# A change to a kernel

A Trainium2 kernel in Tile. Each change is traced through the code before it is run; then its result is given, and at the end why.

## The inputs

From the reference program:

~~~python
D_MODEL = 2048
BATCH = 1
SEQ = 256
DEPTH = 2
GRID_W = 64
CTX_LEN = 256
HEAD_DIM = 128
N_Q_HEADS = 8
N_KV_HEADS = 2
Q_PER_KV = N_Q_HEADS // N_KV_HEADS
ATTN_W = N_Q_HEADS * HEAD_DIM
KV_W = N_KV_HEADS * HEAD_DIM
Q_BLOCK = 128
ATTN_SCALE = HEAD_DIM ** -0.5
ROPE_THETA = 10000.0
AXIS_DIM = HEAD_DIM // 2
N_FREQ = AXIS_DIM // 2
CONV_CH = 1024
CONV_WIDTH = 31
CHUNK = 128
SGU_W = D_MODEL
SGU_GROUPS = 8
SGU_GW = SGU_W // SGU_GROUPS
EV_SPLITS = [KV_W, 2 * KV_W, 2 * KV_W + ATTN_W, 2 * KV_W + 2 * ATTN_W,
             2 * KV_W + 2 * ATTN_W + 2 * CONV_CH]
EV_IN = 2 * KV_W + 2 * ATTN_W + 3 * CONV_CH
EV_MIX = ATTN_W + CONV_CH
OD_IN = 3 * SGU_W
N_EVEN = (DEPTH + 1) // 2
N_ODD = DEPTH // 2
EPS = 1e-6
_first_inputs = first_inputs
_narrow_inputs = first_inputs
DEPTH_2 = 1
ATTN_HEADS = 8
ATTN_HEAD_DIM = 128
ATTN_WIDTH = ATTN_HEADS * ATTN_HEAD_DIM
SSM_WIDTH = D_MODEL // 4
SSM_GROUP = 16
SSM_GROUPS = SSM_WIDTH // SSM_GROUP
SSM_STATE = 64
DT_MIN = 1e-3
def setup_inputs(seed=0):
    out = dict(first_inputs(seed))
    for name, value in second_inputs(seed + 1).items():
        if name != "x":
            out[name + "_2"] = value
    return out
def setup_inputs(seed=0):
    import zlib
    import numpy as np
    out = dict(_drawn_inputs(seed))
    spreads = {}
    factors = {'b_ada_2': 8.0,
     'norm1_w_2': 8.0,
     'b_forget_2': 8.0,
     'q_norm_w_2': 8.0,
     'k_norm_w_2': 8.0,
     'ssm_A_re_2': 64.0,
     'ssm_A_im_2': 64.0,
     'ssm_log_dt_2': 64.0,
     'ssm_B_re_2': 64.0,
     'ssm_B_im_2': 64.0,
     'ssm_C_re_2': 64.0,
     'ssm_C_im_2': 64.0,
     'ssm_D_2': 8.0,
     'w_glu_2': 8.0,
     'b_glu_2': 8.0,
     'w_ssm_up_2': 3.148,
     'norm2_w_2': 8.0,
     'w_peer_q_2': 4.836,
     'peer_sub_keys_2': 4.858,
     'peer_u_2': 5.439,
     'peer_v_2': 4.847}
    for name, (base, spread) in spreads.items():
        noise = np.random.default_rng([zlib.crc32(name.encode()), seed]).standard_normal(out[name].shape)
        drawn = base * np.exp(spread * noise) if base else spread * noise
        out[name] = __import__('jax').numpy.asarray(drawn.astype(out[name].dtype))
    for name, factor in factors.items():
        out[name] = (out[name] * factor).astype(out[name].dtype)
    return out
~~~

## The kernel

This version passes the check below. Parts that the changes do not touch are left out, as marked.

~~~python
import math
from collections import deque
from contextlib import ExitStack
import numpy as np
import concourse.bass as bass
import concourse.tile as tile
from concourse import mybir
F32 = mybir.dt.float32
F32R = mybir.dt.float32r
I32 = mybir.dt.int32
U32 = mybir.dt.uint32
AF = mybir.ActivationFunctionType
ALU = mybir.AluOpType
AX = mybir.AxisListType
PSUM = bass.MemoryType.PSUM
DRAM = bass.MemoryType.DRAM
D = 2048
# ... lines 18 to 38 left out
    at, out = 0, []
# ... lines 40 to 44 left out
    return np.ascontiguousarray(np.concatenate(out, axis=1))
# ... lines 46 to 61 left out
    at, out = 0, []
# ... lines 63 to 67 left out
    rope = np.stack([cos, sin], 0).reshape(2, 2, 128, 128).transpose(2, 0, 1, 3)
# ... lines 69 to 71 left out
def layout(inp):
# ... lines 73 to 111 left out
    k, q, za, glu, zb = w[:, :512], w[:, 512:1536], w[:, 1536:2560], w[:, 2560:4608], w[:, 4608:]
# ... lines 113 to 126 left out
    a["pu"] = _blocks(f["peer_u_2"][0].T)
# ... lines 128 to 133 stand in the diff
        for g in gs:
            for kc in kcs:
                p.append(("w", name, g, kc))
    def ada(kind, l, v):
        return [(kind, l, v, k) for k in range(NK)]
# ... lines 139 to 150 stand in the diff
    p = _mix(p, n, side, 48)
# ... lines 152 to 169 left out
def _mix(p, start, side, span):
    head, tail = p[:start], p[start:]
    out, done = [], 0
    for i, it in enumerate(tail):
        out.append(it)
        want = min(len(side), -(-(i + 1) * len(side) // span))
        out += side[done:want]
# ... lines 177 to 182 stand in the diff
        self.hi, self.lo = hi, lo
    def h(self, kt):
        return self.hi[kt // 4][:, kt % 4, :]
    def l(self, kt):
# ... lines 187 to 193 stand in the diff
        except StopIteration:
            self.done = True
            return None
class K:
    def __init__(self, tc, ins, out, dbg=None, stages=("1", "2", "3", "4")):
        self.tc, self.nc, self.ins, self.out, self.dbg, self.stages = tc, tc.nc, ins, out, dbg, stages
        self.threads = []
        self.keep = {}
    def ar(self, name, dtype=F32, shape=(128, 4, 256)):
        return self.arena.tile(list(shape), dtype, name=name, tag="p4", bufs=NAR)
    def ms(self, name, shape=(128, 512)):
        return self.psm.tile(list(shape), F32, name=name, tag="ms", bufs=4)
    def acc(self, name, shape=(128, 4, 256)):
        return self.psa.tile(list(shape), F32, name=name, tag="acc", bufs=2)
    def sm(self, name, shape, dtype=F32, bufs=2):
        return self.small.tile(list(shape), dtype, name=name, tag=name + "x".join(map(str, shape[1:])), bufs=bufs)
# ... lines 210 to 217 left out
    def issue(self):
        while self.issued < len(self.plan) and self.issued - self.prepped + sum(r[2] is None for r in self.ready) < RAW:
            it = self.plan[self.issued]
            t = self.wr.tile([128, 2048], F32, name="raw", tag="raw", bufs=RAW)
            if it[0] == "w":
                src = self.ins[it[1]][it[2], it[3]]
            else:
                src = self.ins["ada%d" % it[1]][it[3] * 128:(it[3] + 1) * 128, it[2] * 2048:(it[2] + 1) * 2048]
            self.nc.sync.dma_start(t, src)
            self.raws.append(t)
# ... lines 228 to 250 stand in the diff
                self.prep()
# ... lines 252 to 278 stand in the diff
            for t in list(self.threads):
# ... lines 280 to 317 stand in the diff
        if k == 0:
            self.keep["adaps", l, v] = self.ms("adaps")
        ps = self.keep["adaps", l, v]
        c = self.silc[l]
        for q in range(4):
            w = self.silcc[:, k, :] if l == 0 and v < 2 else c[:, k, 0:1].to_broadcast([128, 32])
            nc.tensor.matmul(ps[32 * q:32 * q + 32, :], w, raw[:, q * 512:(q + 1) * 512],
                             start=(k == 0), stop=(k == NK - 1))
        if k == NK - 1:
            sb = self.ar("adasb")
# ... lines 328 to 341 stand in the diff
        pt = self.ms("adapt", (128, 4, 128))
        for b in range(4):
            nc.tensor.transpose(pt[:, b, :], sb.rearrange("p a b -> p (a b)")[:, b * 128:(b + 1) * 128], self.cst("ident"))
        bias = self.col("ada_b%d" % l)[:, v * 16:(v + 1) * 16].rearrange("p (q b) -> p q b", b=4)
        for j in range(2 if (l == 0 and v < 2) else 1):
            m = self.mods[l, v, j]
            nc.vector.tensor_add(m.rearrange("p (q b) -> p q b", b=4),
                                 pt.rearrange("p b (q j) -> p q b j", q=4)[:, :, :, 16 * j], bias)
            self.mod_done(l, v, j)
        yield 0.2
    def ada_d(self, it, raw):
        nc = self.nc
        _, l, v, k = it
        if k == 0:
            self.keep["adaacc", l, v] = (self.ar("adaacc"), self.ar("adaacc"))
        accs = self.keep["adaacc", l, v]
        c = self.silc[l]
        for j in range(2):
            o = accs[j].rearrange("p a b -> p (a b)")
            if k == 0:
                nc.vector.tensor_scalar(o, raw[:, j * 1024:(j + 1) * 1024], c[:, k, 0:1], None, op0=ALU.mult)
            else:
                nc.vector.scalar_tensor_tensor(o, raw[:, j * 1024:(j + 1) * 1024], c[:, k, 0:1], o, op0=ALU.mult, op1=ALU.add)
        if k == NK - 1:
            self.add_first(self.ada_d_end(l, v, accs))
# ... lines 367 to 372 stand in the diff
                             self.ones[:, 0:1], start=(b == 0), stop=True, skip_group_check=True)
        nc.vector.tensor_add(self.mods[l, v, 0], pt, self.col("ada_b%d" % l)[:, v * 16:(v + 1) * 16])
        self.mod_done(l, v, 0)
        yield 0.2
    def mod_done(self, l, v, j):
        scales = {(0, 1): "ng0", (1, 1): "ng1", (2, 1): "n1", (2, 4): "n2"}
        if (l, v) in scales:
            g = self.col(scales[l, v])
            m = self.mods[l, v, j]
            self.nc.vector.scalar_tensor_tensor(m, m, 1.0, g, op0=ALU.add, op1=ALU.mult)
# ... lines 383 to 403 stand in the diff
        if scale is None:
            nc.scalar.activation(sq, xg, AF.Square)
# ... lines 406 to 430 stand in the diff
        self.nc.scalar.activation(h, m, AF.Copy)
        self.nc.vector.tensor_sub(l, m, h.bitcast(F32))
        return h, l
    def begin(self, es):
# ... lines 435 to 437 left out
        self.small = pool("small")
        self.wr, self.wh, self.wl = pool("wr"), pool("wh"), pool("wl")
# ... lines 440 to 443 left out
        es.enter_context(tc.manual_schedule())
# ... lines 445 to 451 stand in the diff
        nc.gpsimd.dma_start(self.pk, self.ins["pk"])
        nc.gpsimd.dma_start(self.sc, self.ins["sc"])
        self.ones = self.consts.tile([128, 128], F32, name="ones")
        nc.vector.memset(self.ones, 1.0)
        self.silc = {}
        self.mods, self.modok = {}, set()
        nmod = {0: [(0, 0), (0, 1), (1, 0), (1, 1), (2, 0)], 1: [(v, 0) for v in range(3)], 2: [(v, 0) for v in range(6)]}
        for l in range(3):
            for v, j in nmod[l]:
                self.mods[l, v, j] = self.consts.tile([128, 16], F32, name=f"mod{l}{v}{j}")
# ... lines 462 to 470 left out
    def cut(self, plan):
# ... lines 472 to 476 left out
        for it in plan:
            if it[0] == "w":
                if it[1] in w:
                    keep.append(it)
# ... lines 481 to 491 stand in the diff
        if self.dbg is not None and name in self.dbg:
            self.nc.gpsimd.dma_start(self.dbg[name], ap)
    def dump_x(self, name):
        if self.dbg is not None and name in self.dbg:
            for g in range(4):
# ... lines 497 to 514 stand in the diff
            assert self.prepped > n
    def headnorm(self, ps, nh, gains, rope, dests, name):
# ... lines 517 to 519 left out
        b = self.ar(name + "b")
# ... lines 521 to 536 stand in the diff
                S = gains[1][:, s, None, :].to_broadcast([128, nh, 128])
                bh = bv[:, s, :].rearrange("p (h d) -> p h d", d=128)
# ... lines 539 to 560 left out
    def rope_tables(self):
# ... lines 562 to 567 left out
        tb = self.ar("ropeg")
        tv = tb.rearrange("p a b -> p (a b)").rearrange("p (w c s d) -> p w c s d", w=2, c=2, s=2)
        for w in range(2):
            g = gr[:, w * 128:(w + 1) * 128]
            for c in range(2):
                nc.vector.tensor_mul(tv[:, w, c], rv[:, c], g[:, None, :].to_broadcast([128, 2, 128]))
# ... lines 574 to 596 stand in the diff
            yp = self.ar("ypad", F32, (128, 2, 256 + 2 * PAD))
            nc.vector.memset(yp[:, :, 0:PAD], 0.0)
# ... lines 599 to 604 stand in the diff
        px = self.acc("kv", (128, 2, 512))
# ... lines 606 to 611 left out
        nc.gpsimd.dma_start(gk, self.ins["rows"][0:1, 128:256].partition_broadcast(128))
# ... lines 613 to 629 stand in the diff
            t = self.ar("szb")
# ... lines 631 to 645 left out
    def wait_plan(self, *keys):
        self.wait_mod(*keys) if any(k not in self.modok for k in keys) else None
    def out_proj(self, name, act, gate, nstat=1, scale=None):
        nc = self.nc
        if nstat == 2:
            both = self.ms("ss", (128, 2, 256))
            self.ss = [both[:, 0, :], both[:, 1, :]]
        else:
            self.ss = [self.ms("ss", (128, 256))]
        for g in range(4):
            ps = self.gemm(name, g, range(4), act)
            for a in range(4):
# ... lines 658 to 666 stand in the diff
                nc.scalar.activation(sq, self.x[g], AF.Square)
# ... lines 668 to 675 stand in the diff
        for c in range(2):
# ... lines 677 to 682 left out
            for t in range(1, CONV_W):
                nc.vector.scalar_tensor_tensor(o, yp[:, c, t:t + 256], w(t), o, op0=ALU.mult, op1=ALU.add)
# ... lines 685 to 715 stand in the diff
                ch = 4 * i + a
                nc.scalar.activation(t[:, a, :], t[:, a, :], AF.Silu, bias=self.col("elb", ch), scale=self.col("elg", ch))
            yield 1.2
        for i, t in enumerate(acc):
            nc.vector.tensor_mul(t, t, szb[i])
            mix.hi[2 + i], mix.lo[2 + i] = self.split(t, "mix")
            yield 2.3
    def attn0(self, h, q, kT, V, out, deps):
        nc = self.nc
        while any(not t.done for t in deps):
            yield "n"
        kv = h // 4
        P = self.ar("P", F32, (128, 2, 512))
        for s in range(2):
            ps = self.ms("S")
            nc.tensor.matmul(ps, q[:, s * 128:(s + 1) * 128], kT[:, kv, :], start=True, stop=True)
            mx = self.sm("mx", (128, 1), bufs=12)
            nc.vector.tensor_reduce(mx, ps, axis=AX.X, op=ALU.max, negate=True)
            nc.vector.tensor_scalar(mx, mx, ATTN_SCALE, None, op0=ALU.mult)
            sm = self.sm("sm", (128, 1), bufs=12)
            nc.scalar.activation(P[:, s, :], ps, AF.Exp, bias=mx, scale=ATTN_SCALE, accum_out=sm)
            nc.vector.reciprocal(sm, sm)
            nc.scalar.activation(P[:, s, :], P[:, s, :], AF.Copy, scale=sm)
        yield 1.6
        yield "n"
        PT = self.ar("PT")
        for k2 in range(2):
            pt = self.ms("PTp", (128, 2, 256))
            for k in range(2):
                for s in range(2):
                    kt = 2 * k2 + k
                    nc.tensor.transpose(pt[:, k, s * 128:(s + 1) * 128], P[:, s, kt * 128:(kt + 1) * 128], self.cst("ident"))
            nc.scalar.activation(PT[:, 2 * k2:2 * k2 + 2, :], pt, AF.Copy)
        yield "n"
        po = self.ms("po", (128, 256))
        for kt in range(4):
            nc.tensor.matmul(po, V[:, kt, kv * 128:(kv + 1) * 128], PT[:, kt, :], start=(kt == 0), stop=(kt == 3))
        nc.scalar.activation(out, po, AF.Copy)
        yield 0.1
    def layer1(self):
# ... lines 756 to 775 left out
        ts = []
# ... lines 777 to 788 left out
    def sgu_ln(self, v, vs):
# ... lines 790 to 795 left out
        for s in range(2):
# ... lines 797 to 800 left out
            sq = self.ar("vsq")
            for j in range(2):
                nc.scalar.activation(sq, v[s][j], AF.Square, bias=mu, accum_out=q[:, j:j + 1])
            yield "n"
# ... lines 805 to 811 stand in the diff
                nc.vector.tensor_mul(v[s][j], v[s][j], lnr[j])
# ... lines 813 to 815 left out
    def sgu_mix(self, g, ln, v, ws, bs, ug, zs, mix):
        nc = self.nc
        nc.vector.tensor_mul(ug, ug, zs)
# ... lines 819 to 824 stand in the diff
        for f2 in range(2):
# ... lines 826 to 838 left out
        mix.hi[g], mix.lo[g] = self.split(m, "mix")
        yield 2.2
    def block2(self):
# ... lines 842 to 854 left out
                nc.vector.scalar_tensor_tensor(self.x[g][:, a, :], self.x[g][:, a, :], self.col("fg", 4 * g + a), r1,
                                               op0=ALU.mult, op1=ALU.mult)
        self.dump_x("x2")
        uT = self.ar("uT")
        ps = self.gemm("w2", 0, range(4), h)
# ... lines 860 to 866 left out
        qT = [self.ar("qT") for _ in range(2)]
        kT = [self.ar("kT") for _ in range(2)]
        V = [self.ar("V") for _ in range(2)]
# ... lines 870 to 883 left out
        at = Split([None] * 2, [None] * 2)
        n0 = sum(t in self.threads for t in hn + [cb])
        heads = [self.add_at(n0 + j, self.attn2(j, qT[j // 4][:, j % 4, :], kT[j // 4][:, j % 4, :], V, at, hn + [cb])) for j in range(8)]
# ... lines 887 to 893 left out
        ps = self.gemm("wglu", 0, [0], gl)
# ... lines 895 to 915 left out
    def forget(self, h):
        nc = self.nc
        wf = self.col("wf")
        wh = self.ar("wfh", F32R, (128, 128))
        wl = self.ar("wfl", F32R, (128, 128))
# ... lines 921 to 923 left out
        ps = self.ms("fp", (128, 256))
# ... lines 925 to 935 left out
        nc.scalar.activation(e, e, AF.Exp, scale=-1.0)
# ... lines 937 to 960 left out
        yield 0.1
    def attn2(self, h, q, k, V, at, deps):
        nc = self.nc
        while any(not t.done for t in deps):
            yield "n"
        cm = self.cst("cmask")
        if h % 4 == 0:
            at.hi[h // 4], at.lo[h // 4] = self.ar("ath", F32R), self.ar("atl", F32R)
        ps = self.ms("S", (128, 384))
        eh = self.cst("ident")[0:8, h:h + 1].to_broadcast([8, 128])
# ... lines 971 to 1028 left out
        nc.scalar.activation(c, x, AF.Sin, scale=0.5)
# ... lines 1030 to 1054 left out
        X = self.ar("ssmx")
# ... lines 1056 to 1100 left out
    def ssm_thread(self, uT, gl):
# ... lines 1102 to 1104 left out
        py = None
        it = self.cst("iota_t")
        for i in range(8):
# ... lines 1108 to 1154 left out
            for j in range(2):
                ct, a = 2 * (i // 4) + j, i % 4
                st = 4 * ct + a
# ... lines 1158 to 1167 left out
        gl.hi[0], gl.lo[0] = self.split(y, "gl")
        yield 1.1
    def peer(self):
# ... lines 1171 to 1179 left out
        self.wd = self.dram.tile([8, 128, 128, 32], F32, name="wd")
# ... lines 1181 to 1189 left out
        for ph in range(PHASES):
            A = LazySplit(self, npg)
            for g in range(npg):
                ps = self.gemm("pu", npg * ph + g, range(4), h)
                raw = self.ar("raw_a")
# ... lines 1195 to 1203 left out
                    nc.scalar.dma_start(self.out[:, g * 1024:(g + 1) * 1024], self.x[g].rearrange("p a t -> p (a t)"))
    def weigh(self, A, g, gg, raw, wt):
        nc = self.nc
        while not wt.done:
            yield "n"
        w = self.ar("wrd", F32, (128, 8, 4, 32))
        nc.sync.dma_start(w, self.wd[:, :, 4 * gg:4 * gg + 4, :].rearrange("b p i t -> p b i t"))
        yield "n"
        nc.vector.tensor_mul(raw.rearrange("p i (b t) -> p i b t", b=8), raw.rearrange("p i (b t) -> p i b t", b=8),
                             w.rearrange("p b i t -> p i b t"))
        yield 1.1
        A.hi[g], A.lo[g] = self.split(raw, "A")
        yield 1.1
    def topk(self, g, q, sk, sel, prev):
# ... lines 1218 to 1220 left out
        for tt in range(2):
            ps = self.ms("sco", (128, 4, 128))
            for hp in range(4):
                c = (4 * g + hp) % 8
                nc.tensor.matmul(ps[:, hp, :], q[:, hp, tt * 128:(tt + 1) * 128], skf[:, c * 128:(c + 1) * 128],
                                 start=(hp == 0), stop=True, skip_group_check=True)
            nc.scalar.activation(S[:, tt, :], ps.rearrange("p a b -> p (a b)"), AF.Copy)
        yield "n"
        while any(not t.done for t in prev):
            yield "n"
        for tt in range(2):
            yield from self.topk_half(g, tt, S, sel)
    def topk_half(self, g, tt, S, sel):
        nc = self.nc
# ... lines 1235 to 1265 left out
        sm = self.sm("tsum", (128, 2))
# ... lines 1267 to 1269 left out
        nc.vector.tensor_reduce(sm, tv, axis=AX.X, op=ALU.add)
# ... lines 1271 to 1280 left out
        nc.vector.max_index(idx[:, 8:16], val[:, 8:16], w)
    def expert_weights(self, tk, sel):
        nc = self.nc
        while any(not t.done for t in tk):
            yield "n"
        cols = self.ar("selT", F32, (128, 3, 256))
        for w in range(3):
            pt = self.ms("selp", (128, 256))
            for tt in range(2):
                nc.tensor.transpose(pt[:, tt * 128:(tt + 1) * 128], sel[:, w, tt, :], self.cst("ident"))
# ... lines 1291 to 1296 stand in the diff
                o = self.ar("oneh", F32, (128, 2, 4, 128))
                for j in range(4):
                    t = tb * 32 + t4 * 4 + j
# ... lines 1300 to 1313 stand in the diff
            st = self.stages
            if "3" in st:
# ... lines 1316 to 1330 left out
    def restart(self, n):
        self.x = self.load_x("x", "xT")
# ... lines 1333 to 1339 stand in the diff
        self.hi, self.lo = [None] * n, [None] * n
    def h(self, kt):
        self.k.finish(self.th[kt // 4])
        return super().h(kt)
_OUT = (128, 16 * T)
def build(nc, arrays, dbg=None, stages=("1", "2", "3", "4")):
    ins = {k: nc.dram_tensor(f"in_{k}_dram", v.shape, mybir.dt.from_np(v.dtype), kind="ExternalInput").ap() for k, v in arrays.items()}
# ... lines 1347 to 1358 left out
~~~

## The check

Each version is built for the chip and then run in the instruction-level simulator with its race detector on. The run must end, and the outputs must be finite and agree with the reference within bounds. A version can fail by a data race, a semaphore race, a deadlock, NaN or inf, wrong values, a read of memory that it has not written, or a refusal by the build. The simulator fills memory that was never written with NaN and refuses most reads of bytes that still belong to an earlier tile. Tile gives a tile its slot at its first write; tiles of one tag take their slots in the order in which the code first writes them, while other ready work may be reordered; a deadlock over slots is found when the kernel is built.

## Change 1, to the kernel above

~~~diff
--- before.py
+++ after.py
@@ -128,6 +128,7 @@
     a["pv"] = _blocks(f["peer_v_2"][0])
     return a
 PHASES = 4
+EV_ORDER = (0, 4, 1, 5, 6, 2, 3, 7, 8, 9, 10)
 def make_plan():
     p = []
     def w(name, gs, kcs):
@@ -139,12 +140,12 @@
     for k in range(NK):
         p.append(("adaP", 0, 1, k))
         p.append(("adaP", 0, 0, k))
-    w("ev", range(0, 4), range(4))
-    w("ev", range(4, 11), range(4))
+    n = len(p)
+    for g in EV_ORDER:
+        w("ev", [g], range(4))
+    w("evo", range(4), range(4))
     side = ada("adaP", 0, 2) + ada("adaP", 1, 1) + ada("adaP", 1, 0)
-    p = _mix(p, len(p) - 28, side, 28)
-    n = len(p)
-    w("evo", range(4), range(4))
+    p = _mix(p, n, side, 54)
     n = len(p)
     w("od", range(12), range(4))
     side = ada("adaD", 1, 2) + ada("adaD", 2, 1) + ada("adaD", 2, 0)
@@ -177,6 +178,8 @@
         done = max(done, want)
     return head + out + side[done:]
 RAW = 3
+LOOK = 4
+ROOM = 1.4
 NAR = 33
 class Split:
     def __init__(self, hi, lo):
@@ -187,7 +190,7 @@
         return self.lo[kt // 4][:, kt % 4, :]
 class Thread:
     def __init__(self, gen):
-        self.gen, self.done = gen, False
+        self.gen, self.done, self.wake = gen, False, 0
     def step(self):
         try:
             return next(self.gen)
@@ -228,23 +231,35 @@
             self.issued += 1
     def prep(self):
         nc = self.nc
-        while self.prepped < len(self.plan):
-            it = self.plan[self.prepped]
+        while self.half is not None or self.prepped < len(self.plan):
+            if self.half is None:
+                it = self.plan[self.prepped]
+                self.issue()
+                raw = self.raws.popleft()
+                self.prepped += 1
+                if it[0] == "adaD":
+                    self.ada_d(it, raw)
+                    self.spend(2.3)
+                    continue
+                if it[0] == "adaP":
+                    self.ready.append((it, raw, None))
+                    return
+                self.half = (it, raw, 0)
+            it, raw, j = self.half
+            hi = self.wh.tile([128, 2, 512], F32R, name="whi", tag="whi", bufs=LOOK)
+            lo = self.wl.tile([128, 2, 512], F32R, name="wlo", tag="wlo", bufs=LOOK)
+            r = raw[:, j * 1024:(j + 1) * 1024]
+            nc.scalar.activation(hi.rearrange("p a n -> p (a n)"), r, AF.Copy)
+            nc.vector.tensor_sub(lo.rearrange("p a n -> p (a n)"), r, hi.bitcast(F32).rearrange("p a n -> p (a n)"))
+            self.ready.append((it + (j,), hi, lo))
+            self.half = (it, raw, 1) if j == 0 else None
             self.issue()
-            raw = self.raws.popleft()
-            self.prepped += 1
-            if it[0] == "w":
-                hi = self.wh.tile([128, 4, 512], F32R, name="whi", tag="whi", bufs=2)
-                lo = self.wl.tile([128, 4, 512], F32R, name="wlo", tag="wlo", bufs=2)
-                nc.scalar.activation(hi.rearrange("p a n -> p (a n)"), raw, AF.Copy)
-                nc.vector.tensor_sub(lo.rearrange("p a n -> p (a n)"), raw, hi.bitcast(F32).rearrange("p a n -> p (a n)"))
-                self.ready.append((it, hi, lo))
-                return
-            if it[0] == "adaD":
-                self.ada_d(it, raw)
-            else:
-                self.ready.append((it, raw, None))
-                return
+            return
+    def ahead(self):
+        while ((self.half is not None or self.prepped < len(self.plan))
+               and sum(r[2] is not None for r in self.ready) < LOOK
+               and sum(r[2] is None for r in self.ready) < RAW - 1):
+            self.prep()
     def take(self, *want):
         while True:
             while not self.ready:
@@ -252,27 +267,35 @@
             it, hi, lo = self.ready.popleft()
             if it[0] == "adaP":
                 self.ada_p(it, hi)
+                self.issue()
                 continue
             assert it[1:] == want, (it, want)
-            while self.prepped < len(self.plan) and not any(r[2] is not None for r in self.ready) and len(self.ready) < RAW - 1:
-                self.prep()
-            self.issue()
             return hi, lo
     def add(self, gen):
+        return self.add_at(len(self.threads), gen)
+    def add_at(self, i, gen):
         t = Thread(gen)
-        self.threads.append(t)
+        self.threads.insert(i, t)
         return t
-    def fill(self, budget=2.3):
+    def add_first(self, gen):
+        return self.add_at(0, gen)
+    def spend(self, us):
+        self.bank -= us
+    def fill(self):
+        self.ahead()
+        self.tick += 1
+        self.bank = min(max(self.bank, -2 * ROOM) + ROOM, 2 * ROOM)
         for t in list(self.threads):
-            while budget > 0:
+            while self.bank > 0 and t.wake <= self.tick:
                 r = t.step()
                 if t.done:
                     self.threads.remove(t)
                     break
-                if r == "n":
+                if isinstance(r, str):
+                    t.wake = self.tick + (2 if r == "n" else 1)
                     break
-                budget -= r
-            if budget <= 0:
+                self.bank -= r
+            if self.bank <= 0:
                 return
     def finish(self, *ts):
         while any(not t.done for t in ts):
@@ -280,38 +303,40 @@
                 t.step()
                 if t.done:
                     self.threads.remove(t)
-    def gemm(self, name, g, kcs, act, kt0=0, fill=2.3):
+    def gemm(self, name, g, kcs, act, kt0=0):
         nc = self.nc
         ps = self.acc("ps")
         n_kc = len(kcs)
         for i, kc in enumerate(kcs):
-            hi, lo = self.take(name, g, kc)
-            for a in range(4):
-                kt = kt0 + 4 * i + a
-                first, last = (i == 0 and a == 0), (i == n_kc - 1 and a == 3)
-                for n in range(4):
-                    s = slice(n * 128, n * 128 + 128)
-                    o = ps[:, n, :]
-                    nc.tensor.matmul(o, hi[:, a, s], act.h(kt), start=first and n % 2 == 0, stop=False, skip_group_check=True)
-                    nc.tensor.matmul(o, hi[:, a, s], act.l(kt), start=False, stop=False, skip_group_check=True)
-                    nc.tensor.matmul(o, lo[:, a, s], act.h(kt), start=False, stop=last, skip_group_check=True)
-            self.fill(fill)
+            for j in range(2):
+                hi, lo = self.take(name, g, kc, j)
+                for a in range(2):
+                    kt = kt0 + 4 * i + 2 * j + a
+                    first, last = (kt == kt0), (kt == kt0 + 4 * n_kc - 1)
+                    for n in range(4):
+                        s = slice(n * 128, n * 128 + 128)
+                        o = ps[:, n, :]
+                        nc.tensor.matmul(o, hi[:, a, s], act.h(kt), start=first and n % 2 == 0, stop=False, skip_group_check=True)
+                        nc.tensor.matmul(o, hi[:, a, s], act.l(kt), start=False, stop=False, skip_group_check=True)
+                        nc.tensor.matmul(o, lo[:, a, s], act.h(kt), start=False, stop=last, skip_group_check=True)
+                self.fill()
         return ps
-    def gemm_tok(self, name, g, kcs, acts, outs, fill=2.3):
+    def gemm_tok(self, name, g, kcs, acts, outs):
         nc = self.nc
         n_kc = len(kcs)
         for i, kc in enumerate(kcs):
-            hi, lo = self.take(name, g, kc)
-            for act, out in zip(acts, outs):
-                for a in range(4):
-                    kt = 4 * i + a
-                    first, last = (i == 0 and a == 0), (i == n_kc - 1 and a == 3)
-                    for tt in range(2):
-                        s = slice(tt * 128, tt * 128 + 128)
-                        nc.tensor.matmul(out[tt], act.h(kt)[:, s], hi[:, a, :], start=first, stop=False)
-                        nc.tensor.matmul(out[tt], act.h(kt)[:, s], lo[:, a, :], start=False, stop=False)
-                        nc.tensor.matmul(out[tt], act.l(kt)[:, s], hi[:, a, :], start=False, stop=last)
-            self.fill(fill)
+            for j in range(2):
+                hi, lo = self.take(name, g, kc, j)
+                for act, out in zip(acts, outs):
+                    for a in range(2):
+                        kt = 4 * i + 2 * j + a
+                        first, last = (kt == 0), (kt == 4 * n_kc - 1)
+                        for tt in range(2):
+                            s = slice(tt * 128, tt * 128 + 128)
+                            nc.tensor.matmul(out[tt], act.h(kt)[:, s], hi[:, a, :], start=first, stop=False)
+                            nc.tensor.matmul(out[tt], act.h(kt)[:, s], lo[:, a, :], start=False, stop=False)
+                            nc.tensor.matmul(out[tt], act.l(kt)[:, s], hi[:, a, :], start=False, stop=last)
+                self.fill()
     def ada_p(self, it, raw):
         nc = self.nc
         _, l, v, k = it
@@ -328,14 +353,6 @@
             nc.scalar.activation(sb[:, 0:2, :].rearrange("p a b -> p (a b)"), ps, AF.Copy)
             self.add_first(self.ada_p_end(l, v, sb))
             del self.keep["adaps", l, v]
-    def add_at(self, i, gen):
-        t = Thread(gen)
-        self.threads.insert(i, t)
-        return t
-    def add_first(self, gen):
-        t = Thread(gen)
-        self.threads.insert(0, t)
-        return t
     def ada_p_end(self, l, v, sb):
         nc = self.nc
         yield "n"
@@ -367,6 +384,7 @@
             del self.keep["adaacc", l, v]
     def ada_d_end(self, l, v, accs):
         nc = self.nc
+        yield "n"
         pt = self.ms("adapt", (128, 16))
         for b in range(NK):
             nc.tensor.matmul(pt[:, b:b + 1], accs[b // 8].rearrange("p a b -> p (a b)")[:, (b % 8) * 128:(b % 8) * 128 + 128],
@@ -383,21 +401,27 @@
             if l == 2 and v == 1:
                 self.nc.vector.tensor_mul(m, m, self.col("fg"))
         self.modok.add((l, v, j))
-    def rsqrt(self, out, ss, n, shape, pre=None):
-        nc = self.nc
-        if shape[1] == 256:
+    def rsqrt(self, out, ss, n, shape):
+        for _ in self.rsqrt_steps(out, ss, n, shape):
+            pass
+    def rsqrt_steps(self, out, ss, n, shape):
+        nc = self.nc
+        big = shape[1] == 256
+        if big:
             b = self.ar("rq")
             v, y, t = (b[:, i, :] for i in range(3))
         else:
-            b = self.sm("rq", (128, 3) + tuple(shape[1:]))
+            b = self.sm("rq", (128, 3) + tuple(shape[1:]), bufs=3)
             v, y, t = (b[:, i] for i in range(3))
         nc.vector.tensor_scalar(v, ss, 1.0 / n, EPS, op0=ALU.mult, op1=ALU.add)
         nc.scalar.activation(t, v, AF.Sqrt)
+        yield "n"
         nc.vector.reciprocal(y, t)
         nc.vector.tensor_mul(t, y, y)
         nc.vector.tensor_mul(t, t, v)
         nc.vector.tensor_scalar(t, t, -0.5, 1.5, op0=ALU.mult, op1=ALU.add)
         nc.vector.tensor_mul(out, y, t)
+        yield 1.8 if big else 0.9
     def sumsq(self, xg, g, ps, scale=None, n=4):
         nc = self.nc
         sq = self.ar("sq")
@@ -406,25 +430,33 @@
         else:
             for a in range(4):
                 nc.scalar.activation(sq[:, a, :], xg[:, a, :], AF.Square, scale=self.col(scale, g * 4 + a))
-        r = self.sm("sqr", (128, 256))
+        r = self.sm("sqr", (128, 256), bufs=3)
         nc.vector.tensor_reduce(r, sq.rearrange("p a t -> p t a"), axis=AX.X, op=ALU.add)
         nc.tensor.matmul(ps, self.ones, r, start=(g == 0), stop=(g == n - 1), skip_group_check=True)
     def make_h(self, xg, r, scale, shift, name):
-        nc = self.nc
-        hi, lo = [], []
+        act = Split([None] * 4, [None] * 4)
         for g in range(4):
-            u = self.ar("hu")
-            h = self.ar(name + "h", F32R)
-            l = self.ar(name + "l", F32R)
-            for a in range(4):
-                k = g * 4 + a
-                nc.vector.scalar_tensor_tensor(u[:, a, :], xg[g][:, a, :], scale[:, k:k + 1], r, op0=ALU.mult, op1=ALU.mult)
-                nc.scalar.activation(h[:, a, :], u[:, a, :], AF.Identity, bias=shift[:, k:k + 1])
-                nc.vector.scalar_tensor_tensor(l[:, a, :], u[:, a, :], shift[:, k:k + 1], h[:, a, :].bitcast(F32),
-                                               op0=ALU.add, op1=ALU.subtract)
-            hi.append(h)
-            lo.append(l)
-        return Split(hi, lo)
+            for _ in self.h_group(act, g, xg, r, scale, shift, name):
+                pass
+        return act
+    def h_group(self, act, g, xg, r, scale, shift, name):
+        nc = self.nc
+        u = self.ar("hu")
+        h = act.hi[g] = self.ar(name + "h", F32R)
+        l = act.lo[g] = self.ar(name + "l", F32R)
+        for a in range(4):
+            k = g * 4 + a
+            nc.vector.scalar_tensor_tensor(u[:, a, :], xg[g][:, a, :], scale[:, k:k + 1], r, op0=ALU.mult, op1=ALU.mult)
+            nc.scalar.activation(h[:, a, :], u[:, a, :], AF.Identity, bias=shift[:, k:k + 1])
+            yield 0.4
+        for a in range(4):
+            k = g * 4 + a
+            nc.vector.scalar_tensor_tensor(l[:, a, :], u[:, a, :], shift[:, k:k + 1], h[:, a, :].bitcast(F32),
+                                           op0=ALU.add, op1=ALU.subtract)
+            yield 0.4
+    def h_thread(self, act, xg, r, scale, shift, name):
+        for g in range(4):
+            yield from self.h_group(act, g, xg, r, scale, shift, name)
     def split(self, m, name):
         h = self.ar(name + "h", F32R)
         l = self.ar(name + "l", F32R)
@@ -445,7 +477,8 @@
         self.plan = make_plan()
         self.plan = self.cut(self.plan)
         self.raws, self.ready = deque(), deque()
-        self.issued = self.prepped = 0
+        self.issued = self.prepped = self.tick = 0
+        self.half, self.bank = None, 0.0
         npk = self.ins["pk"].shape[1]
         self.pk = self.consts.tile([128, npk], F32, name="pk")
         self.sc = self.consts.tile([128, SC_ARR.shape[1]], F32, name="sc")
@@ -481,11 +514,30 @@
             elif (it[1], it[2]) in a:
                 keep.append(it)
         return keep
-    def load_x(self, name, key):
+    def ctx_thread(self, hc):
+        nc = self.nc
+        ctx = self.load_x("ctx", "cT", nc.gpsimd)
+        yield "n"
+        yield "n"
+        ps = self.ms("ss", (128, 256))
+        for g in range(4):
+            sq = self.ar("sq")
+            nc.scalar.activation(sq, ctx[g], AF.Square)
+            yield "n"
+            q = self.sm("sqr", (128, 256), bufs=3)
+            nc.vector.tensor_reduce(q, sq.rearrange("p a t -> p t a"), axis=AX.X, op=ALU.add)
+            yield 1.1
+            yield "n"
+            nc.tensor.matmul(ps, self.ones, q, start=(g == 0), stop=(g == 3), skip_group_check=True)
+        yield "n"
+        r = self.sm("r", (128, 256), bufs=2)
+        yield from self.rsqrt_steps(r, ps, D, (128, 256))
+        yield from self.h_thread(hc, ctx, r, self.mods[0, 1, 1], self.mods[0, 0, 1], "c")
+    def load_x(self, name, key, eng=None):
         xg = []
         for g in range(4):
             t = self.ar(name)
-            self.nc.scalar.dma_start(t.rearrange("p a t -> p (a t)"), self.ins[key][:, g * 1024:(g + 1) * 1024])
+            (eng or self.nc.scalar).dma_start(t.rearrange("p a t -> p (a t)"), self.ins[key][:, g * 1024:(g + 1) * 1024])
             xg.append(t)
         return xg
     def dump(self, name, ap):
@@ -497,18 +549,18 @@
                 self.nc.gpsimd.dma_start(self.dbg[name][:, g * 1024:(g + 1) * 1024], self.x[g].rearrange("p a t -> p (a t)"))
     def wait_mod(self, *keys):
         while any(k not in self.modok for k in keys):
+            if self.ready and self.ready[0][0][0] == "adaP":
+                it, raw, _ = self.ready.popleft()
+                self.ada_p(it, raw)
+                self.issue()
+                continue
             if self.threads:
                 for t in list(self.threads):
                     t.step()
                     if t.done:
                         self.threads.remove(t)
                 continue
-            if self.ready and self.ready[0][0][0] == "adaP":
-                it, raw, _ = self.ready.popleft()
-                self.ada_p(it, raw)
-                self.issue()
-                continue
-            assert not self.ready
+            assert not self.ready and self.half is None
             n = self.prepped
             self.prep()
             self.issue()
@@ -521,16 +573,20 @@
         av = a.rearrange("p a b -> p (a b)")[:, :2 * w].rearrange("p (s w) -> p s w", s=2)
         bv = b.rearrange("p a b -> p (a b)")[:, :2 * w].rearrange("p (s w) -> p s w", s=2)
         for s in range(2):
+            nc.scalar.activation(bv[:, s, :], ps[s], AF.Copy)
             nc.scalar.activation(av[:, s, :], ps[s], AF.Square)
+        return self.headnorm_rest(av, bv, nh, gains, rope, dests)
+    def headnorm_rest(self, av, bv, nh, gains, rope, dests):
+        nc = self.nc
+        yield "n"
         ss = self.sm("hn_s", (128, 2 * nh))
         nc.vector.tensor_reduce(ss, av.rearrange("p s (h d) -> p (s h) d", d=128), axis=AX.X, op=ALU.add)
         r = self.sm("hn_r", (128, 2 * nh), bufs=3)
-        self.rsqrt(r, ss, 128, (128, 2 * nh))
-        for s in range(2):
-            nc.vector.tensor_mul(bv[:, s, :].rearrange("p (h d) -> p h d", d=128),
-                                 ps[s].rearrange("p (h d) -> p h d", d=128),
-                                 r[:, s * nh:(s + 1) * nh, None].to_broadcast([128, nh, 128]))
-        yield 2.6 * nh / 4 + 0.6
+        yield 1.1 * nh / 4
+        yield from self.rsqrt_steps(r, ss, 128, (128, 2 * nh))
+        nc.vector.tensor_mul(bv.rearrange("p s (h d) -> p (s h) d", d=128), bv.rearrange("p s (h d) -> p (s h) d", d=128),
+                             r[:, :, None].to_broadcast([128, 2 * nh, 128]))
+        yield 1.1 * nh / 4
         if rope:
             for s in range(2):
                 C = gains[0][:, s, None, :].to_broadcast([128, nh, 128])
@@ -574,23 +630,21 @@
         return tv
     def layer0(self):
         nc = self.nc
-        self.x = self.load_x("x", "xT")
-        ctx = self.load_x("ctx", "cT")
-        stats = []
-        for xg in (self.x, ctx):
-            ps = self.ms("ss", (128, 256))
-            for g in range(4):
-                self.sumsq(xg[g], g, ps)
-            r = self.sm("r", (128, 256), bufs=2)
-            self.rsqrt(r, ps, D, (128, 256))
-            stats.append(r)
+        self.x = self.load_x("x", "xT", nc.sync)
+        ps = self.ms("ss", (128, 256))
+        for g in range(4):
+            self.sumsq(self.x[g], g, ps)
+        r = self.sm("r", (128, 256), bufs=2)
+        self.rsqrt(r, ps, D, (128, 256))
+        self.wait_mod((0, 0, 0), (0, 1, 0), (0, 0, 1), (0, 1, 1))
+        self.ahead()
+        h = self.make_h(self.x, r, self.mods[0, 1, 0], self.mods[0, 0, 0], "h")
         tv = self.rope_tables()
-        self.wait_mod((0, 0, 0), (0, 1, 0), (0, 0, 1), (0, 1, 1))
-        h = self.make_h(self.x, stats[0], self.mods[0, 1, 0], self.mods[0, 0, 0], "h")
-        hc = self.make_h(ctx, stats[1], self.mods[0, 1, 1], self.mods[0, 0, 1], "c")
+        hc = Split([None] * 4, [None] * 4)
+        thc = self.add(self.ctx_thread(hc))
         cacc = [self.ar("cacc") for _ in range(2)]
         conv = []
-        for g in range(4):
+        def glu(g):
             ps = self.gemm("ev", g, range(4), h)
             sg = self.ar("sg", F32, (128, 2, 256))
             nc.scalar.activation(sg, ps[:, 2:4, :], AF.Sigmoid)
@@ -599,6 +653,8 @@
             nc.vector.memset(yp[:, :, PAD + 256:], 0.0)
             nc.vector.tensor_mul(yp[:, :, PAD:PAD + 256], ps[:, 0:2, :], sg)
             conv.append(self.add(self.conv_taps(g, yp, cacc[g // 2])))
+        glu(0)
+        self.finish(thc)
         kT = self.ar("kT", F32, (128, 2, 512))
         V = self.ar("V")
         pc = [self.ms("kvc") for _ in range(2)]
@@ -613,17 +669,19 @@
         tkc = self.add_first(self.headnorm([p[:, :256] for p in pc], 2, gk, False, [kT[:, j, 256:512] for j in range(2)], "nk"))
         tkx = self.add_first(self.headnorm([p[:, :256] for p in px], 2, (tv[:, 1, 0], tv[:, 1, 1]), True,
                                            [kT[:, j, 0:256] for j in range(2)], "nk"))
+        glu(1)
         qT = [self.ar("qT") for _ in range(2)]
         at = [self.ar("attn") for _ in range(2)]
-        tq, heads = [], []
+        heads = []
         for g in range(2):
             p = self.acc("q", (128, 2, 512))
             p = [p[:, 0, :], p[:, 1, :]]
             self.gemm_tok("ev", 5 + g, range(4), [h], [p])
             t = self.add_first(self.headnorm(p, 4, (tv[:, 0, 0], tv[:, 0, 1]), True, [qT[g][:, j, :] for j in range(4)], "nq"))
             for j in range(4):
-                self.threads.insert(1 + j, Thread(self.attn0(4 * g + j, qT[g][:, j, :], kT, V, at[g][:, j, :], [t, tkc, tkx])))
-                heads.append(self.threads[1 + j])
+                heads.append(self.add_at(1 + 4 * g + j, self.attn0(4 * g + j, qT[g][:, j, :], kT, V, at[g][:, j, :], [t, tkc, tkx])))
+        glu(2)
+        glu(3)
         szb = []
         for g in range(2):
             ps = self.gemm("ev", 7 + g, range(4), h)
@@ -658,9 +716,16 @@
                 k = 4 * g + a
                 nc.vector.scalar_tensor_tensor(self.x[g][:, a, :], ps[:, a, :], gate[:, k:k + 1], self.x[g][:, a, :],
                                                op0=ALU.mult, op1=ALU.add)
-            self.stat_group(g, nstat, scale)
+            self.spend(1.6)
+            if g < 3:
+                st = self.add_first(self.stat_group(g, nstat, scale))
+            else:
+                self.finish(st)
+                for _ in self.stat_group(g, nstat, scale):
+                    pass
     def stat_group(self, g, nstat, scale):
         nc = self.nc
+        rs = []
         for j in range(nstat):
             sq = self.ar("sq")
             if j == 0:
@@ -668,8 +733,12 @@
             else:
                 for a in range(4):
                     nc.scalar.activation(sq[:, a, :], self.x[g][:, a, :], AF.Square, scale=self.col(scale, g * 4 + a))
-            r = self.sm("sqr", (128, 256))
+            r = self.sm("sqr", (128, 256), bufs=3)
             nc.vector.tensor_reduce(r, sq.rearrange("p a t -> p t a"), axis=AX.X, op=ALU.add)
+            rs.append(r)
+            yield 1.1
+        yield "n"
+        for j, r in enumerate(rs):
             nc.tensor.matmul(self.ss[j], self.ones, r, start=(g == 0 and j == 0), stop=(g == 3), skip_group_check=True)
     def conv_taps(self, g, yp, acc):
         nc = self.nc
@@ -685,31 +754,36 @@
                 yield 0.33
     def sum_ch(self, tiles, square):
         nc = self.nc
-        ps = self.ms("lnsum", (128, 256))
+        rs = []
         for i, t in enumerate(tiles):
             src = t
             if square:
                 src = self.ar("lnsq")
                 nc.scalar.activation(src, t, AF.Square)
-            r = self.sm("sqr", (128, 256))
+            r = self.sm("sqr", (128, 256), bufs=3)
             nc.vector.tensor_reduce(r, src.rearrange("p a t -> p t a"), axis=AX.X, op=ALU.add)
+            rs.append(r)
+            yield 1.1
+        yield "n"
+        ps = self.ms("lnsum", (128, 256))
+        for i, r in enumerate(rs):
             nc.tensor.matmul(ps, self.ones, r, start=(i == 0), stop=(i == len(tiles) - 1), skip_group_check=True)
         return ps
     def conv_ln(self, conv, acc, szb, mix):
         nc = self.nc
         while any(not t.done for t in conv):
             yield "n"
-        ps = self.sum_ch(acc, False)
+        ps = yield from self.sum_ch(acc, False)
         yield "n"
         m = self.sm("lnm", (128, 256), bufs=1)
         nc.vector.tensor_scalar(m, ps, 1.0 / 1024, None, op0=ALU.mult)
         for t in acc:
             nc.vector.tensor_sub(t, t, m[:, None, :].to_broadcast([128, 4, 256]))
         yield 2.3
-        ps = self.sum_ch(acc, True)
+        ps = yield from self.sum_ch(acc, True)
         yield "n"
         r = self.sm("lnm", (128, 256), bufs=1)
-        self.rsqrt(r, ps, 1024, (128, 256))
+        yield from self.rsqrt_steps(r, ps, 1024, (128, 256))
         for i, t in enumerate(acc):
             nc.vector.tensor_mul(t, t, r[:, None, :].to_broadcast([128, 4, 256]))
             for a in range(4):
@@ -805,7 +879,7 @@
             qs = self.sm("vqs", (128, 1))
             nc.vector.tensor_add(qs, q[:, 0:1], q[:, 1:2])
             r = self.sm("vr", (128, 1))
-            self.rsqrt(r, qs, D, (128, 1))
+            yield from self.rsqrt_steps(r, qs, D, (128, 1))
             for j in range(2):
                 nc.vector.tensor_scalar(v[s][j], v[s][j], mu, r, op0=ALU.add, op1=ALU.mult)
                 yield 0.7
@@ -819,6 +893,7 @@
         yield 1.1
         while not ln.done:
             yield "n"
+        yield "n"
         wsf = ws.rearrange("p a b -> p (a b)")
         bsf = bs.rearrange("p a b -> p (a b)")
         m = self.ar("mixed")
@@ -1291,6 +1366,13 @@
             nc.scalar.activation(cols[:, w, :], pt, AF.Copy)
         yield "n"
         io = self.cst("iota")
+        def products(o, st, t4):
+            pw = self.ms("pw", (128, 4, 128))
+            for j in range(4):
+                nc.tensor.matmul(pw[:, j, :], o[:, 0, j, :], o[:, 1, j, :], start=(j == 0), stop=True, skip_group_check=True)
+            for q in range(4):
+                nc.scalar.activation(st[q][:, :, 4 * t4:4 * t4 + 4], pw[:, :, 32 * q:32 * q + 32].rearrange("p t i -> p i t"), AF.Copy)
+        last = None
         for tb in range(8):
             st = [self.ar("wst", F32, (128, 32, 32)) for _ in range(4)]
             for t4 in range(8):
@@ -1300,14 +1382,19 @@
                     nc.vector.tensor_scalar(o[:, 0, j, :], io, cols[:, 1, t:t + 1], None, op0=ALU.is_equal)
                     nc.vector.tensor_scalar(o[:, 1, j, :], io, cols[:, 0, t:t + 1], cols[:, 2, t:t + 1],
                                             op0=ALU.is_equal, op1=ALU.mult)
-                pw = self.ms("pw", (128, 4, 128))
-                for j in range(4):
-                    nc.tensor.matmul(pw[:, j, :], o[:, 0, j, :], o[:, 1, j, :], start=(j == 0), stop=True, skip_group_check=True)
-                for q in range(4):
-                    nc.scalar.activation(st[q][:, :, 4 * t4:4 * t4 + 4], pw[:, :, 32 * q:32 * q + 32].rearrange("p t i -> p i t"), AF.Copy)
+                if last is not None:
+                    products(*last)
+                last = (o, st, t4)
                 yield 1.1
-            for q in range(4):
-                nc.scalar.dma_start(self.wd[tb][:, 32 * q:32 * q + 32, :], st[q])
+                yield "t"
+                if t4 == 0 and tb > 0:
+                    self.store_w(tb - 1, prev)
+            prev = st
+        products(*last)
+        self.store_w(7, prev)
+    def store_w(self, tb, st):
+        for q in range(4):
+            self.nc.sync.dma_start(self.wd[tb][:, 32 * q:32 * q + 32, :], st[q])
     def run(self):
         with ExitStack() as es:
             self.begin(es)
@@ -1333,7 +1420,8 @@
         both = self.ms("ss", (128, 2, 256))
         self.ss = [both[:, j, :] for j in range(2)]
         for g in range(4):
-            self.stat_group(g, n, "fg")
+            for _ in self.stat_group(g, n, "fg"):
+                pass
 class LazySplit(Split):
     def __init__(self, k, n):
         self.k, self.th = k, [None] * n
~~~

### Trace

1. Hunks in diff order.
- Plan: `EV_ORDER`; `ev` and `evo` are listed first, then 48 side items are mixed over span 54.
- `LOOK`, `ROOM`, `Thread.wake`.
- `prep`: `whi`/`wlo` become [128,2,512] with 4 buffers, one raw tile is consumed in two halves, and `issue()` follows each half. `ahead` is new.
- `take`, `add*`, `spend`, `fill`: a tick and bank scheduler.
- `gemm`, `gemm_tok`: a half loop `j`. `ada_d_end` gains a yield.
- `rsqrt_steps`, `h_group`, `h_thread`, `ctx_thread`: generators on arena, `rq`, `sqr` and `ms`.
- `wait_mod` pops adaP first. `headnorm` evacuates PSUM at the call.
- `layer0` reordered; `stat_group` and `sum_ch` yield.
- `expert_weights` delays products; `store_w` moves to the sync queue.

2. Plan against consumers. The order is 0,4,1,5,6,2,3,7,8,9,10. `layer0` does `glu(0)`, kv (4), `glu(1)`, `5 + g` (5, 6), `glu(2)`, `glu(3)`, `7 + g` (7, 8); 9 and 10 fall in left-out lines. An item carries `it + (j,)`, so `it[1:]` is (name, g, kc, j), as `take(name, g, kc, j)` wants. There are 44+16=60 weight items. Side item 16, the last of (0,2), is out by item 18, and item 48 by item 54, so the gates and the layer 1 modulations precede their waits. This closes.

3. Half indices. `raw[:, j*1024:...]` holds a=2j and 2j+1 of 512 columns. In `gemm`, kt = kt0+4i+2j+a: i=0 gives 0..3, and the last trip with n_kc=4 gives 12..15. `first` is true only at kt0, `last` only at kt0+15. With start on n=0 and n=2, each of the two banks is cleared once; n=1 and n=3 find their bits clear and overwrite. The Trainium skill's PSUM page gives that rule for groups in disjoint columns. `gemm_tok` has one start per output bank. Closed. Storage of `whi` is 4×4 KiB against 2×8 KiB before: equal.

4. Are four raw tiles live with RAW = 3? In `prep`, `issue()` fills issued−prepped to 3, the pop makes it 2, and after half 0 `self.issue()` starts another DMA: three in `raws` plus the half-read raw. So this DMA D is written in the code before R, the second-half read that frees its slot. It is no overwrite, because Tile makes D wait for the release. The question is a cycle through the in-order sync queue.

5. Trip by hand. `ahead` reaches 4 halves with `half` None. Take half 0 of chunk c; `fill` preps half 0 of c+2 and issues D; threads run; take half 1 of c, matmuls M; the next `fill` starts with `ahead`, which emits R. R needs the `whi` slot of four halves back, that of M. M reads kt 2..3 of a group whose tiles were fetched by `act.h` in half 0, before D. Hence M needs nothing queued behind D for its operands.

6. What can threads place between D and R? `weigh` puts the `wrd` DMA behind D, then yields "n", which wakes two ticks later, after R. `store_w` also lands behind D, but the next `products` comes a tick later owing to `yield "t"`. `finish` ignores wakes, but `LazySplit.h` first calls it at kt%4==0, half 0, where prep parity equals take parity and `half` is None. With adaP items the half stays open only at LOOK: the adaP count cannot grow until the half is closed. Any adaP in `ready` had its DMA issued before D. No printed cycle.

7. Could `popleft` on `raws` find it empty? `ahead` preps with at most one ready adaP, so `issue()` leaves at least two in `raws` unless the plan ends; `prepped < len(plan)` then still guarantees one. `wait_mod` pops front adaPs first, and between gemms `half` is None by the parity argument.

8. PSUM `ms`, 4 buffers. Start: two `adaps`, `ss`, and one `adapt` make four. Under `glu(0)`: `ss` and `adaps`. Under kv: two `kvc` and `adaps`, three, with the ctx thread ended by `self.finish(thc)`. `headnorm` has no printed yield left, so it copies and squares at the call, which frees `kvc` and the `acc` tiles before `glu(1)`. Closed by `nc.scalar.activation(bv[:, s, :], ps[s], AF.Copy)`.

9. Arena of 33. At the peak of the ctx thread the printed lines give at most: x 4, h 8, ctx 4, hc 8, rope table 1, cacc 1, ypad 1, sg 1, hu 1, adasb 1: 30, and `rq` is dead before the `hc` tiles grow. In attention, from the printed lines: x 4, h 8, table, kT, V, qT 2, at 2, up to 4 ypad, 2 cacc make 25, leaving at most 8 for P, PT and headnorm pairs. Wakes and a bank of at most 2.8 keep about two to four heads open. The final wait on the heads is left out. Tight, but no printed step exceeds it.

10. Small tags. `sqr` has 3: a two-statistic group holds 2 over "n". `self.finish(st)` precedes group 3, and eight fills normally retire each earlier group, so the `g == 0` start comes first. `hn_s` has the default 2 and is now live across `yield 1.1 * nh / 4`. Can three be live? In layer 0, kc and kx share one shape (two tiles); the q pair has another. In block 2 the count is left out; a third reduce ahead of the first's read on VectorE would block. Each such thread enters at the front if added as in layer 0, and costs a few µs against 11.2 per gemm, so three look unlikely. `lnm` with one buffer: m is last read before r is written.

11. Context thread. `hc.hi` entries are None until `h_group`; `self.finish(thc)` precedes their use in kv. Its modulations (0,0,1) and (0,1,1) are waited for before the thread is added. `r` has two buffers, and x's r was fully read by `make_h`.

12. Expert weights. At tb=1, t4=0, `last` is (o, st of tb 0, 7); products fills its final columns, then `store_w(0, prev)`. The end does `products(*last)` and `store_w(7, prev)`. New `wst` tiles are first written at t4=1, after the old store, so four wst plus two oneh are live. `weigh` reads only after `wt.done`, through a tracked DRAM tile. Closed.

13. `headnorm_rest` lacks the argument `name`; lines 539 to 560 are left out, so whether they use it cannot be seen.

14. Weighing: no printed line yields a fault. The riskiest access is the fourth raw DMA ahead of the second-half read, closed by `self.ahead()` standing first in `fill`. The residual risk is a slot deadlock in `hn_s` or the arena. The forecast is a pass.

Verdict before the run: it passes the check (chance of passing: 73 in 100).

### Result

The version deadlocked.

~~~text
DeadlockException: Deadlock detected!
Tile sqr_8867 (needed by I-8868, InstTensorReduce from kernel.py::737) is waiting for a slot of tag 'sqr256' of pool 'small' (bufs=3); all of that tag's slots are held by sqr_8410, sqr_8479, sqr_8736.
Tile raw_8900 (needed by I-8901, InstDMACopy from kernel.py::229) is waiting for a slot of tag 'raw' (without tag= or offset=, a tile's tag is its name) of pool 'wr' (bufs=3); all of that tag's slots are held by raw_8770, raw_8826, raw_8832.
If the tiles on a line above must be live at the same time, raise bufs= for their tag or give some of them another tag.
  line 1443, in kernel: build(nc, arrays)
  line 1436, in build: with tile.TileContext(nc) as tc:
~~~

## Trying a fix

Step 10 found the tag but took each group to retire before the next. `sqr_8867` is written by the reduce of `stat_group`; `sqr_8410`, `sqr_8479` and `sqr_8736` hold all 3 buffers. The spacing fits two groups of two statistics one gemm apart, so `nstat` is likely 2 here. The change lets a group keep its `sqr` tiles over `yield 1.1` and `yield "n"`, while `spend` (2.3 per adaD item, 1.6 per group) can keep `bank` at or below 0. `add_first` puts the newer group in front, so it writes its second `sqr` before the older group's matmuls. Those stand later on TensorE, behind matmuls whose `lo` comes from VectorE behind the blocked reduce; `raw_8900` waits in consequence. A repair can order the groups before their first tile. That also protects the `g == 0` start, which a fourth buffer would not. `hn_s`, `hn_r` and the small `rq` carry the same slip: likely four headnorms in `block2`.

~~~diff
--- before.py
+++ after.py
@@ -412,5 +412,5 @@
             v, y, t = (b[:, i, :] for i in range(3))
         else:
-            b = self.sm("rq", (128, 3) + tuple(shape[1:]), bufs=3)
+            b = self.sm("rq", (128, 3) + tuple(shape[1:]), bufs=4)
             v, y, t = (b[:, i] for i in range(3))
         nc.vector.tensor_scalar(v, ss, 1.0 / n, EPS, op0=ALU.mult, op1=ALU.add)
@@ -580,7 +580,7 @@
         nc = self.nc
         yield "n"
-        ss = self.sm("hn_s", (128, 2 * nh))
+        ss = self.sm("hn_s", (128, 2 * nh), bufs=4)
         nc.vector.tensor_reduce(ss, av.rearrange("p s (h d) -> p (s h) d", d=128), axis=AX.X, op=ALU.add)
-        r = self.sm("hn_r", (128, 2 * nh), bufs=3)
+        r = self.sm("hn_r", (128, 2 * nh), bufs=4)
         yield 1.1 * nh / 4
         yield from self.rsqrt_steps(r, ss, 128, (128, 2 * nh))
@@ -719,10 +719,12 @@
             self.spend(1.6)
             if g < 3:
-                st = self.add_first(self.stat_group(g, nstat, scale))
+                st = self.add_first(self.stat_group(g, nstat, scale, [st] if g else []))
             else:
                 self.finish(st)
                 for _ in self.stat_group(g, nstat, scale):
                     pass
-    def stat_group(self, g, nstat, scale):
+    def stat_group(self, g, nstat, scale, prev=()):
+        while any(not t.done for t in prev):
+            yield "n"
         nc = self.nc
         rs = []
~~~

A group now writes no `sqr` until the group before it has issued its matmuls, so at most two are held, and the start comes first. `finish(st)` steps every thread, so the chain ends before group 3. The added small buffers cost a few hundred bytes per partition. The main risk is a second deadlock hidden behind this one: starved headnorm or `ada_d_end` threads hold arena tiles in `block2`. A pass is somewhat more likely than not. Chance of passing: 64 in 100.

The patched version was refused by the build.

~~~text
ValueError: Not enough space for pool "arena" with 132 kb per partition, max_allocated=0 in MemoryType.SB. There was 131.65625 kb per partition left
  Pool allocated at kernel.py:468
  line 1445, in kernel: build(nc, arrays)
  line 1439, in build: K(tc, ins, out, dbg, stages).run()
  line 1401, in run: with ExitStack() as es:
~~~

### A second try, on top of the first

The first try's patch fell short on space; the run does not test its cause, since the build stopped in `begin`, before any thread. Pool `arena` needs 132 kb per partition and 131.65625 was left: 352 bytes short. The try added two `hn_s`, one `hn_r` and one small `rq` per shape. With tiles padded to 32 bytes and widths of 4, 8 and 1, that is 128 + 64 + 192 = 384 bytes, so about 32 were free. A repair has to return at least 352 bytes. The third `sqr` buffer, 1024 bytes, is no longer needed: with the groups chained, a group holds two at most and its matmuls are written before the next group's first reduce. `sum_ch` also holds two, and `ctx_thread` one. The headnorm buffers guard threads that can starve in the same way, so they stay.

~~~diff
--- before.py
+++ after.py
@@ -431,5 +431,5 @@
             for a in range(4):
                 nc.scalar.activation(sq[:, a, :], xg[:, a, :], AF.Square, scale=self.col(scale, g * 4 + a))
-        r = self.sm("sqr", (128, 256), bufs=3)
+        r = self.sm("sqr", (128, 256), bufs=2)
         nc.vector.tensor_reduce(r, sq.rearrange("p a t -> p t a"), axis=AX.X, op=ALU.add)
         nc.tensor.matmul(ps, self.ones, r, start=(g == 0), stop=(g == n - 1), skip_group_check=True)
@@ -525,5 +525,5 @@
             nc.scalar.activation(sq, ctx[g], AF.Square)
             yield "n"
-            q = self.sm("sqr", (128, 256), bufs=3)
+            q = self.sm("sqr", (128, 256), bufs=2)
             nc.vector.tensor_reduce(q, sq.rearrange("p a t -> p t a"), axis=AX.X, op=ALU.add)
             yield 1.1
@@ -736,5 +736,5 @@
                 for a in range(4):
                     nc.scalar.activation(sq[:, a, :], self.x[g][:, a, :], AF.Square, scale=self.col(scale, g * 4 + a))
-            r = self.sm("sqr", (128, 256), bufs=3)
+            r = self.sm("sqr", (128, 256), bufs=2)
             nc.vector.tensor_reduce(r, sq.rearrange("p a t -> p t a"), axis=AX.X, op=ALU.add)
             rs.append(r)
@@ -763,5 +763,5 @@
                 src = self.ar("lnsq")
                 nc.scalar.activation(src, t, AF.Square)
-            r = self.sm("sqr", (128, 256), bufs=3)
+            r = self.sm("sqr", (128, 256), bufs=2)
             nc.vector.tensor_reduce(r, src.rearrange("p a t -> p t a"), axis=AX.X, op=ALU.add)
             rs.append(r)
~~~

The pool `small` shrinks by 1024 bytes per partition, so `arena` fits with some 670 to spare. Two `sqr` slots suffice if no printed user overlaps another: the context thread ends before the conv norm starts, and the conv norm likely ends before `out_proj`. A left-out user of the tag would break that. Beyond it, an arena deadlock among starved threads in `block2` may still show, as no run has reached that far. Chance of passing: 66 in 100.

The patched version passed the check.

The run confirms that chained groups with two `sqr` buffers build and pass in the simulator; it was not run on a chip. The patch cures the fault and gives up overlap between groups and the third buffer. No run tested the `hn_s`, `hn_r` and `rq` buffers alone; they rest on a guess about left-out headnorms. `out_proj` could instead finish each group before adding the next. "the build stopped in `begin`, before any thread" is false: the message places it at `with ExitStack() as es:` in `run`, with no frame in `begin`; line 468 only allocated the pool.

## Why change 1 failed

The deciding rule comes from Tile's slot rule and each engine's program order, which `tc.manual_schedule()` keeps here: a first write needs a free slot, and when none is free the reader that releases one must not stand behind that write. Before the change each reduce was followed at once by its matmul, so no younger group could come between them.

The second message has a rule of its own: the buffers of every tag in the SBUF pools that are open together share one partition's space, so a buffer added to `small` is taken from what is left for `arena`.

On a chip. The build stops while the instructions are being ordered, so no program exists and nothing reaches a chip.

On a chip. The build of the first patched version stops for want of space for a pool, so no program exists and nothing reaches a chip. The build stops while the instructions are being ordered, so no program exists and nothing reaches a chip.

The trace in hindsight. Step 10 went wrong: "eight fills normally retire each earlier group" was never run by hand. `fill` adds 1.4 per half and clamps the bank at -2.8 before adding; a group of two statistics costs 2.2. Where one `adaD` item accompanies each chunk, two fills earn 2.8 and 0.5 remains: 2.0 per four chunks, less 1.6, leaves 0.4 against 2.2. How densely `adaD` meets this projection is not printed, but nothing printed guarantees retirement either. The step's "`self.finish(st)` precedes group 3" was no protection for groups 1 and 2, which were added with no wait at all; the same unproved order carried its claim about the `g == 0` start.

Step 14 put the slot risk on `hn_s` or the arena, not `sqr`. The patched version gives `hn_s` two more buffers, but no run shows that they were needed.

Step 6 was also wrong to say that the next `products` comes a tick after `store_w`: `yield "t"` stands before `store_w`, and the next trip of the loop reaches `products` with no yield between. The message does not tie the deadlock to that slip.

To carry over. When straight-line code becomes a budgeted generator that holds pool tiles across yields, count the tiles with the newest instance in front and the older ones parked. Then either give the tag a buffer for every tile that can be held at once, or make the next instance wait for the earlier one before its first tile. An average number of fills bounds nothing. Where the order of the instances itself matters, as with the `g == 0` start here, of these two only the wait helps.
